# A change to a kernel

A Trainium2 kernel in Tile. Each change is traced through the code before it is run; then its result is given, and at the end why.

## The inputs

From the reference program:

~~~python
D_MODEL = 1024
BATCH = 1
SEQ = 512
DEPTH = 2
HEAD_DIM = 64
A_HEADS = 16
A_WIDTH = A_HEADS * HEAD_DIM
DILATED_PAIRS = ((128, 1), (512, 4), (2048, 16))
B_HEADS = D_MODEL // (2 * HEAD_DIM)
B_QK_WIDTH = 2 * B_HEADS * HEAD_DIM
B_V_DIM = 2 * HEAD_DIM
B_WIDTH = B_HEADS * B_V_DIM
IN_WIDTHS = (A_WIDTH, A_WIDTH, A_WIDTH, A_WIDTH,
             B_QK_WIDTH, B_QK_WIDTH, B_WIDTH, B_WIDTH,
             D_MODEL, D_MODEL)
IN_TOTAL = sum(IN_WIDTHS)
ROPE_THETA = 500000.0
ROPE_DIM = HEAD_DIM // 4
Q_BLOCK = 128
RMS_EPS = 1e-6
SUBLN_EPS = 1e-5
NEG = -1e30
kernel_name = 'hybrid_dilated_diff_gated_trunk'
_drawn_inputs = setup_inputs
def setup_inputs(seed: int = 0) -> dict:
    key = jax.random.key(seed)
    ks = jax.random.split(key, 16)
    f32 = jnp.float32
    x = jax.random.normal(ks[0], (BATCH, SEQ, D_MODEL), f32)
    norm_w = 1.0 + 0.02 * jax.random.normal(ks[1], (DEPTH, D_MODEL), f32)
    w_in = jax.random.normal(ks[2], (DEPTH, D_MODEL, IN_TOTAL), f32) * D_MODEL ** -0.5
    lambda_q1 = 0.1 * jax.random.normal(ks[3], (DEPTH, HEAD_DIM), f32)
    lambda_k1 = 0.1 * jax.random.normal(ks[4], (DEPTH, HEAD_DIM), f32)
    lambda_q2 = 0.1 * jax.random.normal(ks[5], (DEPTH, HEAD_DIM), f32)
    lambda_k2 = 0.1 * jax.random.normal(ks[6], (DEPTH, HEAD_DIM), f32)
    subln_w = 1.0 + 0.02 * jax.random.normal(ks[7], (DEPTH, B_V_DIM), f32)
    w_proj_a = jax.random.normal(ks[8], (DEPTH, A_WIDTH, D_MODEL), f32) * A_WIDTH ** -0.5
    w_proj_b = jax.random.normal(ks[9], (DEPTH, B_WIDTH, D_MODEL), f32) * B_WIDTH ** -0.5
    w_out = jax.random.normal(ks[10], (DEPTH, D_MODEL, D_MODEL), f32) * D_MODEL ** -0.5
    final_norm_w = 1.0 + 0.02 * jax.random.normal(ks[11], (D_MODEL,), f32)
    return {'x': x, 'norm_w': norm_w, 'w_in': w_in,
            'lambda_q1': lambda_q1, 'lambda_k1': lambda_k1,
            'lambda_q2': lambda_q2, 'lambda_k2': lambda_k2,
            'subln_w': subln_w, 'w_proj_a': w_proj_a, 'w_proj_b': w_proj_b,
            'w_out': w_out, 'final_norm_w': final_norm_w}
def setup_inputs(seed=0):
    import zlib
    import numpy as np
    out = dict(_drawn_inputs(seed))
    spreads = {}
    factors = {'norm_w': 3.663, 'subln_w': 8.0, 'final_norm_w': 2.828}
    for name, (base, spread) in spreads.items():
        noise = np.random.default_rng([zlib.crc32(name.encode()), seed]).standard_normal(out[name].shape)
        drawn = base * np.exp(spread * noise) if base else spread * noise
        out[name] = jnp.asarray(drawn.astype(out[name].dtype))
    for name, factor in factors.items():
        out[name] = (out[name] * factor).astype(out[name].dtype)
    return out
~~~

## The kernel

This version passes the check below. Parts that the changes do not touch are left out, as marked.

~~~python
import math
from contextlib import ExitStack
import numpy as np
import concourse.bass as bass
import concourse.tile as tile
from concourse import mybir
from concourse._compat import with_exitstack
F32 = mybir.dt.float32
F32R = mybir.dt.float32r
AF = mybir.ActivationFunctionType
OP = mybir.AluOpType
PSUM = bass.MemoryType.PSUM
DRAM = bass.MemoryType.DRAM
P = 128
T = 512
D = 1024
NB = 8
DEPTH = 2
HD = 64
SCALE = HD ** -0.5
BIG = 1e30
SWAP = [(i ^ 8) if i < 16 else i for i in range(32)]
def bits(ap):
    return ap.bitcast(F32)
@with_exitstack
def trunk_kernel(ctx: ExitStack, tc: tile.TileContext, x, xtok, ws, norm_w, subln_w, final_w, lams, negb, rope,
                 ident_in, out):
    nc = tc.nc
    fix = ctx.enter_context(tc.tile_pool(name="fix", bufs=1))
    blk = ctx.enter_context(tc.tile_pool(name="blk", bufs=32))
    wpool = ctx.enter_context(tc.tile_pool(name="wpool", bufs=3))
    att = ctx.enter_context(tc.tile_pool(name="att", bufs=2))
    tmp = ctx.enter_context(tc.tile_pool(name="tmp", bufs=10))
    small = ctx.enter_context(tc.tile_pool(name="small", bufs=4))
    psj = ctx.enter_context(tc.tile_pool(name="psj", bufs=3, space=PSUM))
    pss = ctx.enter_context(tc.tile_pool(name="pss", bufs=2, space=PSUM))
    pst = ctx.enter_context(tc.tile_pool(name="pst", bufs=2, space=PSUM))
    pso = ctx.enter_context(tc.tile_pool(name="pso", bufs=1, space=PSUM))
    dram = ctx.enter_context(tc.tile_pool(name="dram", bufs=1, space=DRAM))
    x1_dram = dram.tile([4, P, 2, T], F32, name="x1_dram")
    pa_dram = dram.tile([DEPTH, 4, P, D], F32, name="pa_dram")
    g_dram = dram.tile([DEPTH, 2, 4, P, D], F32, name="g_dram")
    v_dram = dram.tile([DEPTH, 2, 8, P, 4, P], F32, name="v_dram")
    yb_dram = dram.tile([DEPTH, 6, P, 2, T], F32, name="yb_dram")
    def b4(name):
        return blk.tile([P, 2, T], F32R, tag="b4", name=name)
    def f4(name):
        return blk.tile([P, 2, T], F32, tag="b4", name=name)
    def t2(name):
        return tmp.tile([P, T], F32, tag="t2", name=name)
    chunks, loads = plan()
    preps, need, first_prep, first_load = [], [], [], []
    n = 0
    for c, ch in enumerate(chunks):
        first_prep.append(len(preps))
        first_load.append(n)
        if ch[0] == "S":
            preps += [(c, i) for i in range(14)]
            need += [n + k for k in (3, 4, 4, 4, 5, 6, 6, 6)] + [n + 8] * 6
            n += 8
        else:
# ... lines 62 to 64 left out
            n += m
    raw, whi, wlo = {}, {}, {}
    n_load = [0]
    n_prep = [0]
    quarters = {}
    def load_to(i):
        while n_load[0] < min(i, len(loads)):
            j = n_load[0]
            if loads[j][0] == "add":
                n_load[0] += 1
                continue
            raw[j] = f4(f"raw{j}")
            to = raw[j].rearrange("p a t -> p (a t)")
            nc.sync.dma_start(to, ws[j])
            n_load[0] += 1
    def split(j, src):
        whi[j] = wpool.tile([P, 1024], F32R, tag="whi", name=f"whi{j}")
        wlo[j] = wpool.tile([P, 1024], F32R, tag="wlo", name=f"wlo{j}")
        nc.scalar.activation(whi[j], src, AF.Copy)
        nc.vector.tensor_tensor(wlo[j], src, bits(whi[j]), OP.subtract)
    def flat(t):
        return t.rearrange("p a t -> p (a t)")
    def sum_of(c, name, p, of, add):
        t = quarters[c, name, p] = f4(f"{name}_{c}{p}")
        nc.scalar.activation(flat(t), flat(of), AF.Copy, scale=-1.0)
        nc.gpsimd.dma_start(out=flat(t), in_=add, accum_op=OP.add)
    def stage_S(c, p):
        l0 = first_load[c]
        load_to(l0 + p + 1)
        quarters[c, "11", p] = raw.pop(l0 + p)
        sum_of(c, "T1", p, quarters[c, "11", p], ws[l0 + 6 + p])
    def prep_S(j, c, i):
        l0, q, p = first_load[c], quarters, i % 2
        if i < 2:
            q[c, "22", p] = raw.pop(l0 + 2 + p)
        elif i in (6, 7):
            q[c, "21", p] = raw.pop(l0 + 4 + p)
        name = ("11", "T1", "T2", "21", "T3", "22", "21")[i // 2]
        split(j, flat(q[c, name, p]))
        if i < 2:
            sum_of(c, "T3", p, q[c, "22", p], ws[l0 + 6 + p])
        elif i < 4:
            q[c, "T2", p] = f4(f"T2_{c}{p}")
            nc.vector.tensor_tensor(q[c, "T2", p], q[c, "T1", p], q[c, "22", p], OP.subtract)
        elif i in (8, 9):
            nc.vector.tensor_tensor(q[c, "21", p], q[c, "21", p], q[c, "T2", p], OP.add)
    def prep_to(i):
        while n_prep[0] <= min(i, len(preps) - 1):
            j = n_prep[0]
            c, k = preps[j]
# ... lines 115 to 117 left out
            else:
                split(j, flat(raw.pop(first_load[c] + k)))
            n_prep[0] += 1
            load_to(need[min(j + 3, len(need) - 1)])
            if j + 2 < len(preps):
                c, k = preps[j + 2]
                if chunks[c][0] == "S" and k < 2:
                    stage_S(c, k)
    chunk_no = [0]
    def next_chunk(what):
        c = chunk_no[0]
        chunk_no[0] += 1
        assert chunks[c][1] == what, (chunks[c], what)
        return c, first_prep[c]
    nw = fix.tile([P, DEPTH, NB], F32, name="nw")
    nc.sync.dma_start(nw, norm_w)
    ident = fix.tile([P, P], F32, name="ident")
    sw_in = fix.tile([P, DEPTH], F32, name="sw_in")
    nbt = fix.tile([P, 2, T], F32, name="nbt")
    ct = fix.tile([P, T], F32, name="ct")
    st = fix.tile([P, T], F32, name="st")
    rb = fix.tile([P, T], F32, name="rb")
    mhalf = fix.tile([P, 4], F32, name="mhalf")
    nc.vector.memset(mhalf, -0.5)
    pt0 = fix.tile([P, 2, 512], F32R, name="pt0")
    pt1 = fix.tile([P, 2, 640], F32R, name="pt1")
    pt2 = fix.tile([P, 2, 256], F32R, name="pt2")
    nc.gpsimd.memset(bits(pt1[:, :, 0:128]), 0.0)
    st_ = {"y": {}, "z": {}, "v": {}, "qk": {}}
    def h_block(layer, k, src):
        if k % 2 == 0 and (layer, k // 2) not in st_["hf"]:
            st_["hf"][layer, k // 2] = f4(f"hf{layer}{k // 2}")
        f = st_["hf"][layer, k // 2][:, k % 2]
        nc.scalar.activation(f, src, AF.Copy, scale=nw[:, layer, k:k + 1])
        h = b4(f"h{layer}_{k}")
        nc.vector.tensor_copy(h[:, 0], f)
        nc.vector.tensor_tensor(h[:, 1], f, bits(h[:, 0]), OP.subtract)
        st_["hnew"][k] = h
    LO, HI = slice(0, 256), slice(256, 512)
# ... lines 157 to 171 left out
    def h_split(layer, names):
        for name in names:
            for j in range(2):
                t = st_["sf"][name, j].rearrange("p k t -> p (k t)")
                s = b4(f"{name}_{layer}{j}")
                nc.scalar.activation(s[:, 0], t, AF.Copy)
                nc.vector.tensor_tensor(s[:, 1], t, bits(s[:, 0]), OP.subtract)
                st_["s"][name, j] = s
    def inv_sqrt(r, ps, scale, eps):
        nc.vector.tensor_scalar(r, ps[:, 0:4], scale, eps, OP.mult, OP.add)
        nc.gpsimd.tensor_tensor(r, r, mhalf, OP.pow)
    def square(layer, tb, c, src):
        if "ss" not in st_:
            st_["ss"] = small.tile([P, 2, 4], F32, tag="ssum", name=f"ss{layer}", bufs=2)
        ss = st_["ss"]
        scr = tmp.tile([P, T], F32, tag="t2", name=f"scr{layer}{tb}{c}")
        nc.scalar.activation(scr, src, AF.Square, accum_out=ss[:, c, tb:tb + 1])
    def rstd_cols():
        ss = st_.pop("ss")
        r = small.tile([P, 4], F32, tag="rstd", name="rstd", bufs=2)
        nc.vector.tensor_tensor(r, ss[:, 0], ss[:, 1], OP.add)
        inv_sqrt(r, r, 1.0 / D, 1e-6)
        st_["rcol"] = r
    def layer_tables():
        ps = pst.tile([P, T], F32, tag="t", name="ps_rb")
        for tb in range(4):
            nc.tensor.transpose(ps[:, tb * P:(tb + 1) * P], st_["rcol"][:, tb:tb + 1].to_broadcast([P, P]), ident)
        nc.scalar.activation(rb, ps, AF.Copy)
        nc.gpsimd.tensor_tensor(ct, rb, ct, OP.mult)
        nc.gpsimd.tensor_tensor(st, rb, st, OP.mult)
    def proj_T(what, rhs, evac, pool=None, tag="pj"):
        steps = []
        c, j0 = next_chunk(what)
        hold = {}
        def step(b, k):
            if b == 0 and k == 0:
                prep_to(j0 + 2)
            if k == 0:
                hold[b] = (pool or psj).tile([P, T], F32, tag=tag, name=f"pj{c}_{b}")
# ... lines 211 to 222 left out
        return steps
    def tok3(ps, hh, hl, wi, o, n, first, last):
        w_h, w_l = whi[wi][:, o:o + n], wlo[wi][:, o:o + n]
        nc.tensor.matmul(ps, hh, w_h, start=first, stop=False, skip_group_check=True)
        nc.tensor.matmul(ps, hh, w_l, start=False, stop=False, skip_group_check=True)
        nc.tensor.matmul(ps, hl, w_h, start=False, stop=last, skip_group_check=True)
    def proj_V(what, lhs, evac):
        steps = []
        c, j0 = next_chunk(what)
        hold = {}
        def step(tb, k):
            if tb == 0 and k == 0:
                prep_to(j0 + 2)
            if k == 0:
                hold[tb] = psj.tile([P, T], F32, tag="pj", name=f"pv{c}_{tb}")
            hb, t = lhs(k), slice(tb * P, tb * P + P)
            tok3(hold[tb][:, :256], hb[:, 0, t], hb[:, 1, t], j0 + k // 4, 256 * (k % 4), 256, k == 0, k == 7)
            if tb == 3 and k == 3:
                prep_to(j0 + 3)
            if k == 7:
                evac(tb, hold.pop(tb))
        for tb in range(4):
            for k in range(8):
                steps.append((360, lambda tb=tb, k=k: step(tb, k)))
        return steps
    ring = [0]
    def bank(name):
        ring[0] += 1
        pool, tag = (psj, "pj") if ring[0] % 5 < 3 else (pss, "s")
        return pool.tile([P, T], F32, tag=tag, name=name)
    def proj_W(what, lhs, evac):
        steps = []
        c, j0 = next_chunk(what)
        hold = {}
        def step(k, tb):
            if tb == 0 and k % 2 == 0:
                prep_to(j0 + k // 2 + 2)
            if k == 0:
                hold[tb] = bank(f"pw{c}_{tb}")
            hb, t = lhs(k), slice(tb * P, tb * P + P)
            tok3(hold[tb], hb[:, 0, t], hb[:, 1, t], j0 + k // 2, 512 * (k % 2), 512, k == 0, k == 7)
            if k == 7:
                evac(tb, hold.pop(tb))
# ... lines 266 to 269 left out
    def proj_S(what, evac, hook=None):
        steps = []
        c, j0 = next_chunk(what)
        X, Y, Z, cp = {}, {}, {}, {}
        def operand(i, kk, a):
            if i in (0, 3, 6):
                hb = st_["h"][kk + (0, 4)[i > 0]]
                o = 128 * a + (256 if i == 6 else 0)
            else:
                hb = st_["s"][{1: "S1", 2: "S2", 4: "S3", 5: "S4"}[i], kk // 2]
                o = 256 * (kk % 2) + 128 * a
            return hb[:, 0, o:o + P], hb[:, 1, o:o + P]
        def keep(name, ps, a):
            cp[name, a] = t2(f"{name}_{c}{a}")
            nc.scalar.activation(cp[name, a], ps, AF.Copy)
        def add(name, ps, a):
            t = cp.pop((name, a))
            nc.vector.tensor_tensor(t, ps, t, OP.add)
            return t
        def done(i, a):
            if i == 0:
                keep("c1", X[a], a)
            elif i == 1:
                keep("c5", Y[a], a)
            elif i == 2:
                keep("c2", X[a], a)
            elif i == 3:
                evac(a, 0, add("c1", Z.pop(a), a))
            elif i == 4:
                evac(2 + a, 1, add("c5", X[a], a))
            elif i == 5:
                evac(a, 1, add("c2", Y.pop(a), a))
            else:
                evac(2 + a, 0, X.pop(a))
        def step(i, kk, a):
            if a == 0 and kk % 2 == 0:
                prep_to(j0 + 2 * i + kk // 2 + 2)
            if kk == 0:
                if i == 0:
                    X[a] = pss.tile([P, T], F32, tag="s", name=f"X{c}_{a}")
                elif i == 1:
                    Y[a] = psj.tile([P, T], F32, tag="pj", name=f"Y{c}_{a}")
                elif i == 3:
                    Z[a] = pst.tile([P, T], F32, tag="t", name=f"Z{c}_{a}")
                if hook:
                    hook(i, a)
            ps = (X, Y, X, Z, X, Y, X)[i][a]
            hh, hl = operand(i, kk, a)
            tok3(ps, hh, hl, j0 + 2 * i + kk // 2, 512 * (kk % 2), 512, kk == 0 and i in (0, 1, 3),
                 kk == 3 and i in (3, 5, 6))
            if kk == 3:
                done(i, a)
        for i in range(7):
            for kk in range(4):
                for a in range(2):
                    steps.append((683, lambda i=i, kk=kk, a=a: step(i, kk, a)))
        return steps
    def hrhs(k):
        return st_["h"][k]
    def move(to, of):
        nc.sync.dma_start(bits(to), bits(of))
    def ev_qk(key):
        def f(b, ps):
            sw = t2(f"sw{key}{b}")
            nc.vector.stream_shuffle(sw, ps, SWAP)
            r = t2(f"rot{key}{b}")
            nc.vector.tensor_tensor(r, ps, ct, OP.mult)
            nc.gpsimd.tensor_tensor(sw, sw, st, OP.mult)
            nc.vector.tensor_tensor(r, r, sw, OP.add)
            hl = b4(f"hl{key}{b}")
            f_ = -SCALE if b == 0 else 1.0
            nc.scalar.activation(hl[:, 1], r, AF.Copy, scale=f_)
            nc.vector.scalar_tensor_tensor(hl[:, 0], r, f_, bits(hl[:, 1]), OP.mult, OP.subtract)
            if b == 0:
                qx = b4(f"qx{key}")
                for half in range(2):
                    mine = slice(64 * half, 64 * half + 64)
                    move(qx[0:64, half], hl[mine, 1])
                    move(qx[64:128, half], hl[mine, 0])
                st_["qk"][key] = [qx]
            else:
                for half in range(2):
                    kx = b4(f"kx{key}{half}")
                    mine = slice(64 * half, 64 * half + 64)
                    move(kx[0:64], hl[mine])
                    move(kx[64:128, 0], hl[mine, 1])
                    move(kx[64:128, 1], hl[mine, 0])
                    st_["qk"][key].append(kx)
        return f
    def ev_v(layer, br):
        def f(tb, half, src):
            v = t2(f"v{layer}{br}{tb}{half}") if (tb >= 2 and half == 0) else src
            nc.scalar.activation(v, src, AF.Copy, scale=st_["rcol"][:, tb:tb + 1])
            to = v_dram[layer, br, 4 * half:4 * half + 4, :, tb].rearrange("u p c -> p u c")
            nc.sync.dma_start(to, v.rearrange("p (u c) -> p u c", u=4))
        return f
    def load_v(key, store):
        store["vf"] = t2(f"vf{key}").rearrange("p (t c) -> p t c", t=4)
        nc.sync.dma_start(store["vf"], v_dram[key[0], key[1], key[2]])
    def split_v(key, store):
        n = 2 if key[1] == 0 else 1
        f = store["vf"].rearrange("p t (h d) -> p t h d", h=n)
        v = b4(f"vt{key}")
        vv = flat(v).rearrange("p (t h s d) -> p t h s d", t=4, h=n, s=2)
        nc.scalar.activation(vv[:, :, :, 0], f, AF.Copy)
        nc.vector.tensor_tensor(vv[:, :, :, 1], f, bits(vv[:, :, :, 0]), OP.subtract)
        store["v"] = flat(v).rearrange("p (t c) -> p t c", t=4)
    def ev_gate(layer, which):
        def f(tb, half, src):
            g = t2(f"g{layer}{which}{tb}{half}") if (tb >= 2 and half == 0) else src
            nc.scalar.activation(g, src, AF.Sigmoid, scale=st_["rcol"][:, tb:tb + 1])
            nc.sync.dma_start(g_dram[layer, which, tb, :, T * half:T * half + T], g)
        return f
    def ev_z(key):
        def f(b, ps):
            if b == 0:
                st_["z"][key] = att.tile([P, 2, T], F32, tag="z", name=f"z{key}")
            z = st_["z"][key]
            nc.vector.tensor_tensor(z[:, b], ps, rb, OP.mult)
            if b == 1:
                nc.scalar.activation(z, z, AF.Silu)
        return f
    def s_steps(key, half, br, store):
        qx, kx = st_["qk"][key][0], st_["qk"][key][1 + half]
        mn = small.tile([P, 4], F32, tag="mn", name=f"mn{key}{half}")
        den = small.tile([P, 4], F32, tag="den", name=f"den{key}{half}")
        pr = store["p", half] = []
        store["den", half] = den
        def s(i):
            n = (i + 1) * P
            ps = pss.tile([P, T], F32, tag="s", name=f"s{key}{half}{i}")
            q = qx[:, half, i * P:(i + 1) * P]
            if i == 1:
                p = att.tile([P, n], F32, tag="p1", bufs=3, name=f"p{key}{half}1")
            else:
                if i == 0:
                    store["pt", half] = f4(f"p{key}{half}").rearrange("p a t -> p (a t)")
                c = (896, 0, 512, 0)[i]
                p = store["pt", half][:, c:c + n]
            bias = nbt[:, br, 384 - 128 * i:512]
            if i == 0:
                nc.tensor.matmul(ps[:, :2 * P], q, kx[:, :, :P], start=True, stop=True)
                nc.vector.tensor_tensor(p, ps[:, :P], bias, OP.add)
                bias = p
                ps = ps[:, P:]
            else:
                nc.tensor.matmul(ps[:, :n], q, kx[:, 0, :n], start=True, stop=False)
                nc.tensor.matmul(ps[:, :n], q, kx[:, 1, :n], start=False, stop=True)
            nc.vector.tensor_tensor_reduce(p, ps[:, :n], bias, 1.0, 3e38, OP.add, OP.min, mn[:, i:i + 1])
            nc.scalar.activation(p, p, AF.Exp, bias=mn[:, i:i + 1], scale=-1.0, accum_out=den[:, i:i + 1])
            pr.append(p)
        return [(520, lambda i=i: s(i)) for i in range(4)]
    def t_steps(key, pr):
        def t(which):
            ps = pst.tile([P, T], F32, tag="t", name=f"t{key}{which}")
            if which == 0:
                todo = [(0, i, i * P) for i in range(4)]
                n, dst = 512, pt0[:, :, 0:512]
            elif which == 1:
                todo = [(3, 3, 0)] + [(1, i, i * P) for i in range(1, 4)]
                n, dst = 512, pt1[:, :, 128:640]
            else:
                todo = [(2, 2, 0), (2, 3, P)]
                n, dst = 256, pt2[:, :, 0:256]
            for j, i, c in todo:
                nc.tensor.transpose(ps[:, c:c + P], pr[i][:, j * P:(j + 1) * P], ident)
            nc.scalar.activation(dst[:, 0], ps[:, :n], AF.Copy)
            nc.vector.tensor_tensor(dst[:, 1], ps[:, :n], bits(dst[:, 0]), OP.subtract)
        return [(440, lambda w=w: t(w)) for w in range(3)]
    def pt_rhs(j, s):
        return [pt0[:, s, 0:512], pt1[:, s, 256:640], pt2[:, s, 0:256], pt1[:, s, 0:256]][j]
    def pt_block(j, i, s):
        t, c = ((pt0, i * P), (pt1, 256 + (i - 1) * P), (pt2, (i - 2) * P), (pt1, P))[j]
        return t[:, s, c:c + P]
    COL = [0, 128, 256, 256]
    def a_pair(layer, u):
        key = (layer, 0, u)
        store = {}
        def norm(half):
            r = small.tile([P, 4], F32, tag="r", name=f"r{key}{half}")
            nc.vector.reciprocal(r, store["den", half])
            for i in range(4):
                p = store["p", half][i]
                nc.scalar.activation(p, p, AF.Copy, scale=r[:, i:i + 1])
        def pv(half):
            o = pso.tile([P, T], F32, tag="o", name=f"o{key}{half}")
            for n, j in enumerate((0, 1, 3, 2)):
                v = store["v"][:, j, P * half:P * half + P]
                for s in range(2):
                    nc.tensor.matmul(o[:, COL[j]:], v, pt_rhs(j, s), start=(n == 0 and s == 0), stop=(n == 3 and s == 1))
            if half == 0:
                store["y"] = t2(f"y{key}")
                mine, other = slice(0, 64), slice(64, 128)
            else:
                mine, other = slice(64, 128), slice(0, 64)
            c = t2(f"c{key}{half}")
            nc.scalar.activation(c[mine], o[other], AF.Copy)
            nc.vector.tensor_tensor(store["y"][mine], o[mine], c[mine], OP.add)
        def fin():
            y = b4(f"ya{key}")
            st_["y"][layer, 0, u] = y
            f = store["y"]
            nc.vector.tensor_tensor(f, f, st_["z"][layer, 0, u // 2][:, u % 2], OP.mult)
            nc.scalar.activation(y[:, 0], f, AF.Copy)
            nc.vector.tensor_tensor(y[:, 1], f, bits(y[:, 0]), OP.subtract)
        def scores(half):
            ss = s_steps(key, half, 0, store)
            if half == 0:
                load_v(key, store)
            else:
                ss = [(0, lambda: split_v(key, store))] + ss
            w, f = ss[-1]
            ss[-1] = (w, lambda: (f(), norm(half)))
            return ss
        def values(half):
            vv = t_steps((key, half), store["p", half]) + [(1200, lambda: pv(half))]
            return vv + [(0, fin)] if half else vv
        return scores, values
    def b_head(layer, u):
        key = (layer, 1, u)
        store = {}
        def comb():
            r = small.tile([P, 4], F32, tag="rb0", name=f"rb{key}")
            q = small.tile([P, 4], F32, tag="rb1", name=f"rq{key}")
            nc.vector.reciprocal(q, store["den", 1])
            nc.vector.reciprocal(r, store["den", 0])
            nc.vector.scalar_tensor_tensor(q, q, nlam[:, layer:layer + 1], store["den", 0], OP.mult, OP.mult)
            store["r"] = r
            for i in range(4):
                p, p2 = store["p", 0][i], store["p", 1][i]
                nc.vector.scalar_tensor_tensor(p, p2, q[:, i:i + 1], p, OP.mult, OP.add)
        def pv(half):
            ps = pso.tile([P, T], F32, tag="o", name=f"o{key}{half}")
            for n in range(2):
                i = 2 * half + n
                for j in range(i + 1):
                    v = store["v"][:, j]
                    for s in range(2):
                        nc.tensor.matmul(ps[:, 256 * n:256 * n + 256], pt_block(j, i, s), v,
                                         start=(j == 0 and s == 0), stop=(j == i and s == 1))
            if half == 0:
                store["o"] = tmp.tile([P, 4, P], F32, tag="t2", name=f"of{key}")
                store["ss"] = small.tile([P, 4], F32, tag="rs", name=f"rs{key}")
            o = store["o"][:, 2 * half:2 * half + 2]
            pp = ps.rearrange("p (n s d) -> p n s d", n=2, s=2)
            nc.scalar.activation(o, pp[:, :, 0], AF.Copy)
            nc.vector.tensor_tensor(o, pp[:, :, 1], o, OP.add)
            for n in range(2):
                i = 2 * half + n
                r = store["r"][:, i:i + 1]
                scr = small.tile([P, P], F32, tag="sqs", name=f"sqs{key}{i}", bufs=2)
                nc.scalar.activation(scr, o[:, n], AF.Square, scale=r, accum_out=store["ss"][:, i:i + 1])
        def rms():
            r = store["ss"]
            inv_sqrt(r, r, 1.0 / P, 1e-5)
        def scale():
            r = store["ss"]
            nc.vector.tensor_tensor(r, r, store["r"], OP.mult)
            o = store["o"]
            nc.vector.tensor_tensor(o, o, r.unsqueeze(2).to_broadcast([P, 4, P]), OP.mult)
        def turn():
            ps = pst.tile([P, T], F32, tag="t", name=f"ot{key}")
            for tb in range(4):
                nc.tensor.transpose(ps[:, tb * P:(tb + 1) * P], store["o"][:, tb], ident)
            f = t2(f"yf{key}")
            z = st_["z"][layer, 1, u // 2][:, u % 2]
            nc.vector.scalar_tensor_tensor(f, ps, subw[:, layer:layer + 1], z, OP.mult, OP.mult)
            y = b4(f"yb{key}")
            st_["y"][layer, 1, u] = y
            nc.scalar.activation(y[:, 0], f, AF.Copy)
            nc.vector.tensor_tensor(y[:, 1], f, bits(y[:, 0]), OP.subtract)
            if u < 6:
                nc.sync.dma_start(yb_dram[layer, u], bits(y))
        def scores(half):
            ss = s_steps(key, half, 1, store)
            if half == 0:
                load_v(key, store)
            else:
                ss = [(0, lambda: split_v(key, store))] + ss
                w, f = ss[-1]
                ss[-1] = (w, lambda: (f(), comb()))
            return ss
        def values(half):
            if half == 0:
                return t_steps((key, 0), store["p", 0]) + [(900, lambda: pv(0)), (900, lambda: pv(1))]
            return [(0, rms), (0, scale), (0, lambda: None), (430, turn)]
        return scores, values
    def back(layer):
        for u in range(6):
            y = st_["y"][layer, 1, u] = b4(f"yr{layer}{u}")
            nc.sync.dma_start(bits(y), yb_dram[layer, u])
    def run(main, side=()):
        tot_m = sum(w for w, _ in main) or 1
        done, j = 0.0, 0
        n = len(side)
        for w, f in main:
            f()
            done += w
            while j < n and (j + 1) / (n + 1) <= done / tot_m:
                side[j][1]()
                j += 1
        while j < n:
            side[j][1]()
            j += 1
    def qk(layer, br, u):
        return lambda: proj_T((layer, "qk", br, u), hrhs, ev_qk((layer, br, u)))
    def zz(layer, br, s):
        return lambda: proj_T((layer, "z", br, s), hrhs, ev_z((layer, br, s)))
    def vs(layer, br):
        return lambda: proj_S((layer, "v", br), ev_v(layer, br))
    def gate(layer, which):
        return lambda: proj_S((layer, "gate", which), ev_gate(layer, which))
    pres = {}
    def pa(layer, i):
        c = slice(256 * i, 256 * i + 256)
        def pre():
            st_["pg", i] = f4(f"pg{layer}{i}").rearrange("p a (b c) -> p (a b) c", b=2)
            nc.sync.dma_start(st_["pg", i], g_dram[layer, 0, :, :, c].rearrange("t p c -> p t c"))
        def ev(tb, ps):
            t = st_["pg", i]
            nc.vector.tensor_tensor(t[:, tb], ps[:, :256], t[:, tb], OP.mult)
            if tb == 3:
                nc.sync.dma_start(pa_dram[layer, :, :, c].rearrange("t p c -> p t c"), t)
        pres[i] = pre
        return lambda: proj_V((layer, "pa", i), lambda k: st_["y"][layer, 0, k], ev)
    def turned(name, of):
        ps = pst.tile([P, T], F32, tag="t", name=name)
        for tb in range(4):
            nc.tensor.transpose(ps[:, tb * P:(tb + 1) * P], of(tb), ident)
        return ps
    def pb(layer, i):
        c = slice(T * i, T * i + T)
        m = {}
        def pre():
            for tb in range(4):
                m[tb] = f4(f"m{layer}{i}{tb}")
                nc.sync.dma_start(m[tb][:, 0], g_dram[layer, 1, tb, :, c])
                nc.sync.dma_start(m[tb][:, 1], pa_dram[layer, tb, :, c])
        def ev(tb, ps):
            g = m[tb]
            nc.vector.tensor_tensor(g[:, 0], ps, g[:, 0], OP.mult)
            nc.vector.tensor_tensor(g[:, 0], g[:, 0], g[:, 1], OP.add)
        def turn(j):
            k = 4 * i + j
            ps = turned(f"mt{layer}{k}", lambda tb: m[tb][:, 0, j * P:(j + 1) * P])
            mm = b4(f"mg{layer}{k}")
            st_["mg", k] = mm
            nc.scalar.activation(mm[:, 0], ps, AF.Copy)
            nc.vector.tensor_tensor(mm[:, 1], ps, bits(mm[:, 0]), OP.subtract)
        def turns():
            return [(300, lambda j=j: turn(j)) for j in range(4)]
        main = lambda: [(0, pre)] + proj_W((layer, "pb", i), lambda k: st_["y"][layer, 1, k], ev)
        return main, turns
    def outp(layer, i):
        c = slice(T * i, T * i + T)
        r = {}
        def pre():
            for tb in range(4):
                r[tb] = t2(f"xr{layer}{i}{tb}")
                nc.sync.dma_start(r[tb], xtok[tb, :, i])
        def ev(tb, ps):
            nc.vector.tensor_tensor(r[tb], ps, r[tb], OP.add)
            nc.sync.dma_start(x1_dram[tb, :, i], r[tb])
            square(layer + 1, tb, i, r[tb])
        def turn(j):
            h_block(layer + 1, 4 * i + j, turned(f"xt{layer}{i}{j}", lambda tb: r[tb][:, j * P:(j + 1) * P]))
        def turns():
            return [(300, lambda j=j: turn(j)) for j in range(4)]
        main = lambda: [(0, pre)] + proj_W((layer, "out", i), lambda k: st_["mg", k], ev)
        return main, turns
    xo = {}
    def final_out(layer, i):
        def pre():
            for tb in range(4):
                if i == 0:
                    xo[tb] = f4(f"xo{tb}")
                nc.sync.dma_start(xo[tb][:, i], x1_dram[tb, :, i])
        def ev(tb, ps):
            r = xo[tb][:, i]
            nc.vector.tensor_tensor(r, ps, r, OP.add)
            square(DEPTH, tb, i, r)
            if i == 1:
                ss = st_["ss"]
                rs = small.tile([P, 2], F32, tag="rf", name=f"rf{tb}")
                nc.vector.tensor_tensor(rs[:, 0:1], ss[:, 0, tb:tb + 1], ss[:, 1, tb:tb + 1], OP.add)
                nc.vector.tensor_scalar(rs[:, 0:1], rs[:, 0:1], 1.0 / D, 1e-6, OP.mult, OP.add)
                nc.gpsimd.tensor_tensor(rs[:, 1:2], rs[:, 0:1], mhalf[:, 0:1], OP.pow)
            nc.vector.tensor_tensor(r, r, fwb[:, i], OP.mult)
            if i == 1:
                nc.scalar.activation(xo[tb][:, 0], xo[tb][:, 0], AF.Copy, scale=rs[:, 1:2])
                nc.sync.dma_start(out[tb, :, 0], xo[tb][:, 0])
                nc.vector.tensor_scalar(xo[tb][:, 1], xo[tb][:, 1], rs[:, 1:2], None, OP.mult)
                nc.sync.dma_start(out[tb, :, 1], xo[tb][:, 1])
        return lambda: [(0, pre)] + proj_W((layer, "out", i), lambda k: st_["mg", k], ev)
    def chain(*parts):
        s = []
        for p in parts:
            s += p()
        return s
    st_["hnew"], st_["hf"], st_["sf"], st_["s"] = {}, {}, {}, {}
    for i in range(4):
        xt = f4(f"x0_{i}")
        st_["hf"][0, i] = xt
        if i == 0:
            for k in range(2):
                nc.sync.dma_start(xt[:, k], x[k])
                load_to(k + 1)
        else:
            nc.sync.dma_start(xt, x[2 * i:2 * i + 2].rearrange("m p t -> p m t"))
    xts = []
    for tb in range(4):
# ... lines 681 to 688 left out
    for tb in range(4):
# ... lines 690 to 693 left out
    nc.sync.dma_start(st, rope[1])
    nc.sync.dma_start(nbt, negb)
    nc.sync.dma_start(sw_in, subln_w)
    nlam = fix.tile([P, DEPTH], F32, name="nlam")
    subw = fix.tile([P, DEPTH], F32, name="subw")
    def lambdas():
        lam_t = t2("lam_t")
        nc.sync.dma_start(lam_t, bass.AP(tensor=lams.tensor, offset=lams.offset, ap=[[0, P], [1, DEPTH * 4 * HD]]))
        lam_in = lam_t.rearrange("p (l i d) -> p l i d", l=DEPTH, i=4)
        e = small.tile([P, DEPTH, 2], F32, tag="lam", name="lam_e", bufs=1)
        scr = small.tile([P, HD], F32, tag="lams", name="lam_s", bufs=1)
        for layer in range(DEPTH):
# ... lines 706 to 709 left out
        for layer in range(DEPTH):
            init = 0.8 - 0.6 * math.exp(-0.3 * layer)
            nc.vector.tensor_tensor(nlam[:, layer:layer + 1], e[:, layer, 1:2], e[:, layer, 0:1], OP.subtract)
            nc.vector.tensor_scalar(nlam[:, layer:layer + 1], nlam[:, layer:layer + 1], -init, None, OP.add)
            nc.vector.tensor_scalar(subw[:, layer:layer + 1], sw_in[:, layer:layer + 1], 1.0 - init, None, OP.mult)
    for layer in range(DEPTH):
        st_["h"] = dict(st_["hnew"])
        st_["hnew"] = {}
        heads = [a_pair(layer, u) for u in range(8)] + [b_head(layer, u) for u in range(8)]
        late = []
        t = []
        for i, pool, tag in ((0, pss, "s"), (1, psj, "pj")):
            t += proj_T((layer, "z", 0, i), hrhs, lambda b, ps, e=ev_z((layer, 0, i)): late.append((e, b, ps)), pool, tag)
        def tables():
            rstd_cols()
            layer_tables()
            for e, b, ps in late:
                e(b, ps)
            late.clear()
        run(t[:25] + [(0, lambda: h_sums(layer, ("S1", "S2"))), (0, lambda: h_split(layer, ("S1", "S2"))), (0, tables)] + t[25:])
        for e, b, ps in late:
            e(b, ps)
        if layer == 0:
            lambdas()
        g = gate(layer, 0)()
        run(g[:4] + [(0, lambda: h_sums(layer, ("S3", "S4")))] + g[4:12] + [(0, lambda: h_split(layer, ("S3", "S4")))] + g[12:])
        run(vs(layer, 0)())
        run(gate(layer, 1)())
        run(qk(layer, 0, 0)())
        run(vs(layer, 1)())
        todo = {"qk": qk, "z": zz, "pa": pa}
        for w, names in enumerate(WINDOWS):
            side = []
            for half in range(2):
                here = heads[w][0](half)
                side += mix(here, heads[w - 1][1](half)) if w else here
            main = chain(*[todo[n[0]](layer, *n[1:]) for n in names])
            main = [(0, pres[n[1]]) for n in names if n[0] == "pa"] + main
            run(main + [(0, lambda: back(layer))] if w == 15 else main, side)
        last = layer + 1 == DEPTH
        b = [pb(layer, i) for i in range(2)]
        rest = heads[15][1](0) + heads[15][1](1) + [(0, lambda: None)] * 2
        if last:
            fwb = f4("fwb")
            nc.sync.dma_start(fwb, bass.AP(tensor=final_w.tensor, offset=final_w.offset, ap=[[0, P], [1, D]]))
            run(b[0][0](), rest)
            run(b[1][0](), b[0][1]())
            run(final_out(layer, 0)(), b[1][1]())
            run(final_out(layer, 1)())
        else:
            o = [outp(layer, i) for i in range(2)]
            run(b[0][0](), rest)
            run(b[1][0](), b[0][1]())
            run(b[1][1]())
            run(o[0][0]())
            nc.sync.dma_start(ct, rope[0])
            nc.sync.dma_start(st, rope[1])
            run(o[1][0](), o[0][1]())
            run(o[1][1]())
def mix(a, b):
    n, m = len(a), len(b)
    steps = [((i + 0.5) / n, 0, a[i]) for i in range(n)] + [((i + 0.6) / m, 1, b[i]) for i in range(m)]
    return [s[2] for s in sorted(steps, key=lambda s: s[:2])]
def windows():
    w = [[] for _ in range(16)]
    for u in range(1, 16):
        w[u - 1].append(("qk", u // 8, u % 8))
    for s, at in ((2, 3), (3, 5), (4, 7), (5, 11), (6, 13), (7, 15)):
        w[at].insert(0, ("z", s // 4, s % 4))
    for i, at in enumerate((9, 10, 12, 14)):
        w[at].append(("pa", i))
    return w
WINDOWS = windows()
def plan():
    chunks, loads = [], []
    r = np.arange
    for layer in range(DEPTH):
        order = [("z", 0, 0), ("z", 0, 1), ("gate", 0), ("v", 0), ("gate", 1), ("qk", 0, 0), ("v", 1)] + [n for w in WINDOWS for n in w]
        order += [(n, i) for n in ("pb", "out") for i in range(2)]
        for n in order:
            kind = {"gate": "S", "v": "S", "qk": "T", "z": "T", "pa": "V", "pb": "W", "out": "W"}[n[0]]
            chunks.append((kind, (layer, *n)))
            mat = n[0] if n[0] in ("pa", "pb", "out") else "in"
            if kind == "S":
                c = 8192 + 1024 * n[1] if n[0] == "gate" else 2048 + 4096 * n[1]
                f = [r(c, c + 512), r(c + 512, c + 1024)]
                for kh, p, fh in ((0, 0, 0), (0, 1, 0), (1, 0, 1), (1, 1, 1), (1, 0, 0), (1, 1, 0), (0, 0, 1), (0, 1, 1)):
                    loads.append((kind if kh >= fh else "add", mat, layer, 512 * kh + 256 * p, 256, f[fh]))
            elif kind == "W":
                for p in range(4):
                    loads.append((kind, mat, layer, 256 * p, 256, r(512 * n[1], 512 * n[1] + 512)))
            else:
                if n[0] == "qk":
                    q = 4096 * n[1] + 128 * n[2]
                    c = np.concatenate([r(q, q + 128), r(q + 1024, q + 1152)])
# ... lines 805 to 807 left out
                for p in range(2):
                    loads.append((kind, mat, layer, 512 * p, 512, c))
    return chunks, loads
def stream(mats):
    loads = plan()[1]
    o = np.empty((len(loads), P, 1024), np.float32)
    for i, (_, mat, layer, r0, n, c) in enumerate(loads):
        w = mats[mat][layer, r0:r0 + n, c[0]:c[0] + len(c)] if c[-1] - c[0] == len(c) - 1 else mats[mat][layer, r0:r0 + n][:, c]
        o[i].reshape(P, n // P, len(c))[:] = w.reshape(n // P, P, len(c)).transpose(1, 0, 2)
    return o
def tables():
    f = np.float32
    a = np.arange(0, 16, 2, dtype=f) / f(16)
    inv = f(1.0) / np.power(500000.0, a.astype(np.float64)).astype(f)
    ang = np.arange(T, dtype=f)[:, None] * inv[None, :].astype(f)
    c, s = np.cos(ang.astype(np.float64)).astype(f), np.sin(ang.astype(np.float64)).astype(f)
    rope = np.zeros((2, P, T), f)
    rope[0] = 1.0
    for h in (0, 64):
        for half in range(2):
# ... lines 828 to 838 left out
def kernel(x, norm_w, w_in, lambda_q1, lambda_k1, lambda_q2, lambda_k2, subln_w, w_proj_a, w_proj_b, w_out,
# ... lines 840 to 856 left out
    args = [nc.dram_tensor(f"{n}_d", a.shape, mybir.dt.from_np(a.dtype), kind="ExternalInput").ap()
            for n, a in arrays.items()]
    o = nc.dram_tensor("out_d", (4, P, 2, T), F32, kind="ExternalOutput").ap()
# ... lines 860 to 865 left out
~~~

## The check

Each version is built for the chip and then run in the instruction-level simulator with its race detector on. The run must end, and the outputs must be finite and agree with the reference within bounds. A version can fail by a data race, a semaphore race, a deadlock, NaN or inf, wrong values, a read of memory that it has not written, or a refusal by the build. The simulator fills memory that was never written with NaN and refuses most reads of bytes that still belong to an earlier tile. Tile gives a tile its slot at its first write; tiles of one tag take their slots in the order in which the code first writes them, while other ready work may be reordered; a deadlock over slots is found when the kernel is built.

## Change 1, to the kernel above

~~~diff
--- before.py
+++ after.py
@@ -19,6 +19,7 @@
 HD = 64
 SCALE = HD ** -0.5
 BIG = 1e30
+LAG = 6000
 SWAP = [(i ^ 8) if i < 16 else i for i in range(32)]
 def bits(ap):
     return ap.bitcast(F32)
@@ -27,7 +28,7 @@
                  ident_in, out):
     nc = tc.nc
     fix = ctx.enter_context(tc.tile_pool(name="fix", bufs=1))
-    blk = ctx.enter_context(tc.tile_pool(name="blk", bufs=32))
+    blk = ctx.enter_context(tc.tile_pool(name="blk", bufs=29))
     wpool = ctx.enter_context(tc.tile_pool(name="wpool", bufs=3))
     att = ctx.enter_context(tc.tile_pool(name="att", bufs=2))
     tmp = ctx.enter_context(tc.tile_pool(name="tmp", bufs=10))
@@ -73,8 +74,11 @@
             if loads[j][0] == "add":
                 n_load[0] += 1
                 continue
-            raw[j] = f4(f"raw{j}")
-            to = raw[j].rearrange("p a t -> p (a t)")
+            if loads[j][0] == "S":
+                t = f4(f"raw{j}")
+            else:
+                t = wpool.tile([P, 2, T], F32, tag="raw", name=f"raw{j}")
+            raw[j], to = t, flat(t)
             nc.sync.dma_start(to, ws[j])
             n_load[0] += 1
     def split(j, src):
@@ -327,7 +331,7 @@
     def hrhs(k):
         return st_["h"][k]
     def move(to, of):
-        nc.sync.dma_start(bits(to), bits(of))
+        nc.gpsimd.dma_start(bits(to), bits(of))
     def ev_qk(key):
         def f(b, ps):
             sw = t2(f"sw{key}{b}")
@@ -361,7 +365,7 @@
             v = t2(f"v{layer}{br}{tb}{half}") if (tb >= 2 and half == 0) else src
             nc.scalar.activation(v, src, AF.Copy, scale=st_["rcol"][:, tb:tb + 1])
             to = v_dram[layer, br, 4 * half:4 * half + 4, :, tb].rearrange("u p c -> p u c")
-            nc.sync.dma_start(to, v.rearrange("p (u c) -> p u c", u=4))
+            nc.scalar.dma_start(to, v.rearrange("p (u c) -> p u c", u=4))
         return f
     def load_v(key, store):
         store["vf"] = t2(f"vf{key}").rearrange("p (t c) -> p t c", t=4)
@@ -378,7 +382,7 @@
         def f(tb, half, src):
             g = t2(f"g{layer}{which}{tb}{half}") if (tb >= 2 and half == 0) else src
             nc.scalar.activation(g, src, AF.Sigmoid, scale=st_["rcol"][:, tb:tb + 1])
-            nc.sync.dma_start(g_dram[layer, which, tb, :, T * half:T * half + T], g)
+            nc.scalar.dma_start(g_dram[layer, which, tb, :, T * half:T * half + T], g)
         return f
     def ev_z(key):
         def f(b, ps):
@@ -390,12 +394,13 @@
                 nc.scalar.activation(z, z, AF.Silu)
         return f
     def s_steps(key, half, br, store):
-        qx, kx = st_["qk"][key][0], st_["qk"][key][1 + half]
-        mn = small.tile([P, 4], F32, tag="mn", name=f"mn{key}{half}")
-        den = small.tile([P, 4], F32, tag="den", name=f"den{key}{half}")
-        pr = store["p", half] = []
-        store["den", half] = den
         def s(i):
+            if i == 0:
+                store["mn", half] = small.tile([P, 4], F32, tag="mn", name=f"mn{key}{half}")
+                store["den", half] = small.tile([P, 4], F32, tag="den", name=f"den{key}{half}")
+                store["p", half] = []
+            qx, kx = st_["qk"][key][0], st_["qk"][key][1 + half]
+            mn, den, pr = store["mn", half], store["den", half], store["p", half]
             n = (i + 1) * P
             ps = pss.tile([P, T], F32, tag="s", name=f"s{key}{half}{i}")
             q = qx[:, half, i * P:(i + 1) * P]
@@ -419,8 +424,9 @@
             nc.scalar.activation(p, p, AF.Exp, bias=mn[:, i:i + 1], scale=-1.0, accum_out=den[:, i:i + 1])
             pr.append(p)
         return [(520, lambda i=i: s(i)) for i in range(4)]
-    def t_steps(key, pr):
+    def t_steps(key, store, half):
         def t(which):
+            pr = store["p", half]
             ps = pst.tile([P, T], F32, tag="t", name=f"t{key}{which}")
             if which == 0:
                 todo = [(0, i, i * P) for i in range(4)]
@@ -475,14 +481,14 @@
         def scores(half):
             ss = s_steps(key, half, 0, store)
             if half == 0:
-                load_v(key, store)
+                ss = [(0, lambda: load_v(key, store))] + ss
             else:
                 ss = [(0, lambda: split_v(key, store))] + ss
             w, f = ss[-1]
             ss[-1] = (w, lambda: (f(), norm(half)))
             return ss
         def values(half):
-            vv = t_steps((key, half), store["p", half]) + [(1200, lambda: pv(half))]
+            vv = t_steps((key, half), store, half) + [(1200, lambda: pv(half))]
             return vv + [(0, fin)] if half else vv
         return scores, values
     def b_head(layer, u):
@@ -539,11 +545,11 @@
             nc.scalar.activation(y[:, 0], f, AF.Copy)
             nc.vector.tensor_tensor(y[:, 1], f, bits(y[:, 0]), OP.subtract)
             if u < 6:
-                nc.sync.dma_start(yb_dram[layer, u], bits(y))
+                nc.gpsimd.dma_start(yb_dram[layer, u], bits(y))
         def scores(half):
             ss = s_steps(key, half, 1, store)
             if half == 0:
-                load_v(key, store)
+                ss = [(0, lambda: load_v(key, store))] + ss
             else:
                 ss = [(0, lambda: split_v(key, store))] + ss
                 w, f = ss[-1]
@@ -551,13 +557,23 @@
             return ss
         def values(half):
             if half == 0:
-                return t_steps((key, 0), store["p", 0]) + [(900, lambda: pv(0)), (900, lambda: pv(1))]
+                return t_steps((key, 0), store, 0) + [(900, lambda: pv(0)), (900, lambda: pv(1))]
             return [(0, rms), (0, scale), (0, lambda: None), (430, turn)]
         return scores, values
     def back(layer):
         for u in range(6):
             y = st_["y"][layer, 1, u] = b4(f"yr{layer}{u}")
             nc.sync.dma_start(bits(y), yb_dram[layer, u])
+    def merge(main, side):
+        done, j = 0.0, 0
+        for w, f in main:
+            f()
+            done += w
+            while j < len(side) and side[j][0] <= done:
+                side[j][1]()
+                j += 1
+        for _, f in side[j:]:
+            f()
     def run(main, side=()):
         tot_m = sum(w for w, _ in main) or 1
         done, j = 0.0, 0
@@ -579,18 +595,19 @@
         return lambda: proj_S((layer, "v", br), ev_v(layer, br))
     def gate(layer, which):
         return lambda: proj_S((layer, "gate", which), ev_gate(layer, which))
-    pres = {}
+    def pres_of(layer, i):
+        def pre():
+            c = slice(256 * i, 256 * i + 256)
+            st_["pg", i] = f4(f"pg{layer}{i}").rearrange("p a (b c) -> p (a b) c", b=2)
+            nc.sync.dma_start(st_["pg", i], g_dram[layer, 0, :, :, c].rearrange("t p c -> p t c"))
+        return pre
     def pa(layer, i):
         c = slice(256 * i, 256 * i + 256)
-        def pre():
-            st_["pg", i] = f4(f"pg{layer}{i}").rearrange("p a (b c) -> p (a b) c", b=2)
-            nc.sync.dma_start(st_["pg", i], g_dram[layer, 0, :, :, c].rearrange("t p c -> p t c"))
         def ev(tb, ps):
             t = st_["pg", i]
             nc.vector.tensor_tensor(t[:, tb], ps[:, :256], t[:, tb], OP.mult)
             if tb == 3:
-                nc.sync.dma_start(pa_dram[layer, :, :, c].rearrange("t p c -> p t c"), t)
-        pres[i] = pre
+                nc.gpsimd.dma_start(pa_dram[layer, :, :, c].rearrange("t p c -> p t c"), t)
         return lambda: proj_V((layer, "pa", i), lambda k: st_["y"][layer, 0, k], ev)
     def turned(name, of):
         ps = pst.tile([P, T], F32, tag="t", name=name)
@@ -629,7 +646,7 @@
                 nc.sync.dma_start(r[tb], xtok[tb, :, i])
         def ev(tb, ps):
             nc.vector.tensor_tensor(r[tb], ps, r[tb], OP.add)
-            nc.sync.dma_start(x1_dram[tb, :, i], r[tb])
+            nc.gpsimd.dma_start(x1_dram[tb, :, i], r[tb])
             square(layer + 1, tb, i, r[tb])
         def turn(j):
             h_block(layer + 1, 4 * i + j, turned(f"xt{layer}{i}{j}", lambda tb: r[tb][:, j * P:(j + 1) * P]))
@@ -738,27 +755,32 @@
         run(qk(layer, 0, 0)())
         run(vs(layer, 1)())
         todo = {"qk": qk, "z": zz, "pa": pa}
-        for w, names in enumerate(WINDOWS):
-            side = []
-            for half in range(2):
-                here = heads[w][0](half)
-                side += mix(here, heads[w - 1][1](half)) if w else here
-            main = chain(*[todo[n[0]](layer, *n[1:]) for n in names])
-            main = [(0, pres[n[1]]) for n in names if n[0] == "pa"] + main
-            run(main + [(0, lambda: back(layer))] if w == 15 else main, side)
+        main, side = [], []
+        for w in range(17):
+            names = WINDOWS[w] if w < 16 else []
+            here = [heads[w][0](half) if w < 16 else [] for half in range(2)]
+            there = [heads[w - 1][1](half) if w else [] for half in range(2)]
+            steps = mix(here[0], there[0]) + mix(here[1], there[1])
+            new = [(0, pres_of(layer, n[1])) for n in names if n[0] == "pa"]
+            new += chain(*[todo[n[0]](layer, *n[1:]) for n in names])
+            if w == 15:
+                new.append((0, lambda: back(layer)))
+            if w == 16:
+                b = [pb(layer, i) for i in range(2)]
+                new = b[0][0]()
+            start, length = sum(m[0] for m in main), sum(m[0] for m in new) * (0.7 if w == 16 else 1)
+            side += [(start + LAG * (w < 16 or 0.5) + length * (j + 1) / (len(steps) + 1), f) for j, (_, f) in enumerate(steps)]
+            main += new
+        merge(main, side)
         last = layer + 1 == DEPTH
-        b = [pb(layer, i) for i in range(2)]
-        rest = heads[15][1](0) + heads[15][1](1) + [(0, lambda: None)] * 2
         if last:
             fwb = f4("fwb")
             nc.sync.dma_start(fwb, bass.AP(tensor=final_w.tensor, offset=final_w.offset, ap=[[0, P], [1, D]]))
-            run(b[0][0](), rest)
             run(b[1][0](), b[0][1]())
             run(final_out(layer, 0)(), b[1][1]())
             run(final_out(layer, 1)())
         else:
             o = [outp(layer, i) for i in range(2)]
-            run(b[0][0](), rest)
             run(b[1][0](), b[0][1]())
             run(b[1][1]())
             run(o[0][0]())
@@ -774,9 +796,9 @@
     w = [[] for _ in range(16)]
     for u in range(1, 16):
         w[u - 1].append(("qk", u // 8, u % 8))
-    for s, at in ((2, 3), (3, 5), (4, 7), (5, 11), (6, 13), (7, 15)):
-        w[at].insert(0, ("z", s // 4, s % 4))
-    for i, at in enumerate((9, 10, 12, 14)):
+    for s, at in ((2, 3), (3, 5), (4, 7), (5, 11), (6, 13), (7, 14)):
+        w[at].append(("z", s // 4, s % 4))
+    for i, at in enumerate((9, 10, 11, 12)):
         w[at].append(("pa", i))
     return w
 WINDOWS = windows()
~~~

### Trace

1. Hunks in order.
 - `LAG = 6000`; `blk` goes from 32 to 29 slots of 4 KiB.
 - `load_to`: raws of kinds T, V and W go to `wpool` tag `raw` (3 slots); S raws stay in `b4`.
 - `move`, the `yb_dram`, `pa_dram` and `x1_dram` stores go to the gpsimd queue; the `v_dram` and `g_dram` stores go to the scalar queue.
 - `s_steps` and `t_steps` take `mn`, `den` and `p` out of `store` when they run; `load_v` becomes a side step.
 - `merge` is new; `pres_of` replaces `pres`.
 - Windows 0 to 16 become one `main` list and one `side` list with thresholds; pb 0 is window 16.
 - `windows()`: z goes behind qk, z 7 moves from window 15 to 14, pa moves from 9, 10, 12, 14 to 9, 10, 11, 12.

2. Space. `blk` gives back 3 × 4 KiB per partition. Tag `raw` takes 3 × (2 × 512 × 4) = 12 KiB. The sum is unchanged.

3. Raw slots. `prep_to` emits `split(j, ...)` and then `load_to(need[min(j + 3, len(need) - 1)])`. With one load per prep, raws j+1, j+2 and j+3 are outstanding after split j: three tiles in three slots. The `need` entries of non-S chunks are in left-out lines, so the count rests on that form. Each slot that the loads in `prep_to` reuse is freed by a split already emitted.

4. DMA queues. All moved copies are plain SBUF and DRAM transfers of one dtype, since `bits` makes both sides of `move` F32. The Trainium skill allows plain DMA from the Sync, Activation and Pool queues. Queue order across them is no guarantee, but every tile and DRAM tile is tracked, so the waits come from the dependencies.

5. Late binding. `st_["qk"][key]` is now read inside `s(i)`. Scores of head w have thresholds at or above start_w + 6000, and for w > 0 qk of head w is main work of window w-1. `store["p", half]` is created at i = 0, before `norm`, `comb` and the transposes in list order. No missing key arises.

6. Step weights. `proj_S` charges 683 for three matmuls of 512 columns, `proj_V` charges 360. The weight in `proj_T` is left out; with 16 steps of about 683 a chunk is about 10,928. Window 14 has qk 15 and z(1,3): L of about 21,856.

7. z timing. Can a head need z before it exists? z(1,2) is in window 13 behind qk: its second evacuation is at start_13 + 21,856. Head 12's `turn` is last in side 13, at about start_13 + 6000 + 0.95 × 21,856 = start_13 + 26,763, so it comes later. Two `z` slots: z(1,3) is first written near start_14 + 16,400, and needs z(1,1), last read by head 11's `turn`, emitted before start_13 + 6000.

8. pa timing. pa 0 reads `st_["y"][layer, 0, 7]`, made by head 7's `fin` in side 8, with threshold below start_9 + 6000. qk 10 precedes pa 0 in window 9, so its first step is near start_9 + 10,928. The tile exists by then.

9. `b4` count. Around start_9 + 5464: h 8, ya 7 (ya 7 to come), pg 1, qk 9 three, qx and hl of head 10 two, p of head 8 two, v two. That is 25. With head 8's qx and one kx held, and a p of head 7, it would be 28. Near start_10 + 5464 a similar sum gives at most 28. Both lie below 29, and every release needed lies in code already emitted. No deadlock over slots follows.

10. Window 15 and `back`. `WINDOWS[15]` is now empty: qk ends in window 14, z 7 moved to 14, pa ends at 12. So `new` is only `(0, lambda: back(layer))`, of weight 0, placed in `main` directly behind window 14's last z step. When does `merge` call it? After the z step, `done` = start_15 = start_14 + L; side steps with thresholds up to that are emitted, then `back` runs.

11. Which side steps remain then? Side 14 holds head 14's scores and head 13's values. Half 0 has 5 + 5 steps, half 1 has 5 + 4, so n = 19. In half 1 both last entries sort at 0.9 and the `there` entry comes second at the latest, so head 13's `turn` is j = 18. Its threshold is start_14 + 6000 + L × 19/20. Compared with start_14 + L, it is later whenever 6000 > L/20, that is L < 120,000. Over 32 steps a weight of 3,750 each would be needed to escape; 683 is far below. The unseen `proj_T` weight does not decide this.

12. What does `back` read? It loops `for u in range(6)` and issues `nc.sync.dma_start(bits(y), yb_dram[layer, u])`. Head 13 is `b_head(layer, 5)`. The only writer of `yb_dram[layer, 5]` is the `turn` line `nc.gpsimd.dma_start(yb_dram[layer, u], bits(y))` for u = 5. By step 11 that line is emitted after `back`. For u = 4, head 12's `turn` ends side 13, at most start_14 + 6000, and is already emitted; u = 0 to 3 likewise. So exactly u = 5 is read before it is written.

13. Can dependency tracking repair it? It orders accesses as emitted: the read first, the write after it as a write after a read. Nothing earlier wrote `yb_dram[0, 5]`. In layer 1 the index is `yb_dram[1, 5]`, again untouched. In the old code `back` closed window 15, and `run` had drained all of window 14's side before.

14. Does the loaded value matter? `back` sets `st_["y"][layer, 1, 5]` to `yr`, and `turn` later sets it to its own `y`. Main step k = 5 of pb 0 runs after 20 steps, about 13,660 past start_15; `turn` is at about start_15 + 4,907. So pb uses the right tile and the `yr` copy has no reader. The outputs would stay right; the fault is the read of unwritten DRAM itself.

15. The end of the side list. Side 15 all has threshold start_15 + 6000, so y 6 comes around step 9 of pb 0. Side 16 has 9 steps, thresholds start + 3000 + 0.7 × 21,856 × (j+1)/10, last about 16,769 (step 25). k = 7 begins after step 28. Both tiles precede their use.

16. Weighing. Space, slots, z, pa and the late names close. The certain fault on every schedule is `back` loading `yb_dram[0, 5]` ahead of its only writer. The simulator is expected to object to a read of never-written memory; only because the loaded copy is dead does a pass remain thinkable. The forecast is a read of unwritten memory.

Verdict before the run: it reads memory that it has not written, or goes out of bounds (chance of passing: 17 in 100).

### Result

The version deadlocked.

~~~text
DeadlockException: Deadlock detected!
Tile s(0, 1, 6)12_5866 (needed by I-5867, InstMatmult from kernel.py::421) is waiting for a slot of tag 's' of pool 'pss' (bufs=2); all of that tag's slots are held by pw32_2_5858, pw32_3_5862.
Tile pw33_1_6228 (needed by I-6229, InstMatmult from kernel.py::230) is waiting for a slot of tag 'pj' of pool 'psj' (bufs=3); all of that tag's slots are held by pw32_0_5844, pw32_1_5854, pw33_0_6224.
Tile whi118_6218 (needed by I-6220, InstActivation from kernel.py::87) is waiting for a slot of tag 'whi' of pool 'wpool' (bufs=3); all of that tag's slots are held by whi115_5908, whi116_6124, whi117_6158.
Tile raw97_6222 (needed by I-6223, InstDMACopy from kernel.py::82) is waiting for a slot of tag 'raw' of pool 'wpool' (bufs=3); all of that tag's slots are held by raw94_5912, raw95_6128, raw96_6162.
If the tiles on a line above must be live at the same time, raise bufs= for their tag or give some of them another tag.
  line 882, in kernel: with tile.TileContext(nc, schedule_with_timeline_sim=True) as tc:
~~~

## Trying a fix

`bank` gives chunk 32 (pb 0) `pw32_2` and `pw32_3`, both slots of tag `s`, at k = 0 and frees them at k = 7. That step needs `st_["y"][0, 1, 7]`, and k = 6 needs head 14's. Yet score tile `s(0, 1, 6)12` of head 14 is emitted behind those banks and wants an `s` slot: a cycle. The `pj`, `whi` and `raw` lines wait behind pb 0. `LAG` set it off: with L about 21,856 (`proj_T` weights likely 683), side 14 from j = 14 on passes start_15, and side 15 sits at start_15 + 6000. Formerly window 15 drained before pb 0. Every score must precede pb 0; restoring z 7 alone would leave the 6000 tail. The same drain cures `back`, which steps 11 and 12 find ahead of head 13's `turn`.

~~~diff
--- before.py
+++ after.py
@@ -764,7 +764,8 @@
             new = [(0, pres_of(layer, n[1])) for n in names if n[0] == "pa"]
             new += chain(*[todo[n[0]](layer, *n[1:]) for n in names])
-            if w == 15:
-                new.append((0, lambda: back(layer)))
             if w == 16:
+                merge(main, side)
+                main, side = [], []
+                back(layer)
                 b = [pb(layer, i) for i in range(2)]
                 new = b[0][0]()
~~~

`merge` drains its whole side before pb 0 takes a bank, so pb 0 overlaps only head 15's values, which use `pst` and `pso`. `back` now follows every `yb_dram` store. Window 16 keeps its relative thresholds: the last is near 16,769, ahead of k = 7. At `back` the `b4` tiles number at most about 23 of 29, and the space total is unchanged. What remains is a later fault in layer 1 or a value error hidden by the deadlock. Chance of passing: 82 in 100.

The patched version passed the check.

The pass bears out that pb 0 and the scores closed the cycle, and that the early `back` is gone too; neither part of the hunk was tested alone, and the version was not run on a chip. It cures the fault. "Every score must precede pb 0" is too strong: preceding `pw32_3` suffices. The 16,769 rests on left-out `proj_W` weights. If `proj_T` steps weigh about 683, which is also left out, five steps of side 14 lose their main work; all of side 15 does in any case.

## Why change 1 failed

A tag's slots must not all be held by tiles whose release depends on a step that still needs one. The rule follows from the message and `bufs=2`. Before the change `run` emptied window 15's side before pb 0, so only head 15's values, on `pst` and `pso`, ran beside its four banks. `back` needs its own rule: a load must be emitted behind the store that fills its bytes.

On a chip. The build stops while the instructions are being ordered, so no program exists and nothing reaches a chip.

The trace in hindsight. Step 15 saw the place: "Side 15 all has threshold start_15 + 6000, so y 6 comes around step 9 of pb 0". It checked that tiles are emitted before use, but never asked which PSUM slots head 14's and 15's scores take while pb 0 holds four. `bank`, the `hold` dictionary of `proj_W` and `pss` with `bufs=2` are printed. Step 9 concluded "No deadlock over slots follows" from tag `b4` alone, and step 16 repeated that slots close. Step 11 already had the 19 side steps; testing the late scores instead of only `turn` would have found the cycle.

Steps 11 and 12 hold: the emission order puts `back` ahead of head 13's `turn`. The build stopped before that read could be run. The patched version lacks it, since the drain emits every `turn` with u below 6 before `back`.

To carry over. When a change delays side work past a window boundary, list every tag that the delayed steps take and compare it with accumulators which the next phase holds open. Check especially whether those accumulators can only close on the delayed work's own result.
